# A change to a kernel

A Trainium2 kernel in Tile. Each change is traced through the code before it is run; then its result is given, and at the end why.

## The inputs

From the reference program:

~~~python
D_MODEL = 1024
BATCH = 1
SEQ = 2048
DEPTH = 1
D_INNER = D_MODEL
HEAD_DIM = 64
N_HEADS = D_INNER // HEAD_DIM
N_MIXERS = 2
GRID_W = 64
NA_ROWS = 8
NA_COLS = 16
NA_QBLOCK = 16
NA_KBLOCK = NA_QBLOCK + NA_COLS
DIL_PAIRS = ((128, 1), (512, 4), (2048, 16))
N_DIL_GROUPS = len(DIL_PAIRS)
RMS_EPS = 1e-6
NEG_INF = -1e30
kernel_name = "hybrid_natten_dilated_encoder"
_drawn_inputs = setup_inputs
def setup_inputs(seed: int = 0) -> dict:
    key = jax.random.key(seed)
    ks = jax.random.split(key, 10)
    f32 = jnp.float32
    n_in_a = 4 * D_INNER
    n_in_b = (3 * N_DIL_GROUPS + 1) * D_INNER
    return {
        "x": jax.random.normal(ks[0], (BATCH, SEQ, D_MODEL), f32),
        "norm_0": 1.0 + 0.02 * jax.random.normal(ks[1], (D_MODEL,), f32),
        "w_in_0": jax.random.normal(ks[2], (D_MODEL, n_in_a), f32) * D_MODEL ** -0.5,
        "rpb_0": 0.02 * jax.random.normal(ks[3], (N_HEADS, 2 * NA_ROWS - 1, 2 * NA_COLS - 1), f32),
        "w_out_0": jax.random.normal(ks[4], (D_INNER, D_MODEL), f32) * D_INNER ** -0.5,
        "norm_1": 1.0 + 0.02 * jax.random.normal(ks[5], (D_MODEL,), f32),
        "w_in_1": jax.random.normal(ks[6], (D_MODEL, n_in_b), f32) * D_MODEL ** -0.5,
        "w_out_1": jax.random.normal(ks[7], (D_INNER, D_MODEL), f32) * D_INNER ** -0.5,
        "norm_f": 1.0 + 0.02 * jax.random.normal(ks[8], (D_MODEL,), f32),
    }
def setup_inputs(seed=0):
    import zlib
    import numpy as np
    out = dict(_drawn_inputs(seed))
    spreads = {}
    factors = {'norm_0': 8.0, 'rpb_0': 24.106, 'norm_f': 8.985}
    for name, (base, spread) in spreads.items():
        noise = np.random.default_rng([zlib.crc32(name.encode()), seed]).standard_normal(out[name].shape)
        drawn = base * np.exp(spread * noise) if base else spread * noise
        out[name] = __import__('jax').numpy.asarray(drawn.astype(out[name].dtype))
    for name, factor in factors.items():
        out[name] = (out[name] * factor).astype(out[name].dtype)
    return out
~~~

## The kernel

This version passes the check below. Parts that the changes do not touch are left out, as marked.

~~~python
from contextlib import ExitStack
from types import SimpleNamespace
import numpy as np
import concourse.bass as bass
import concourse.tile as tile
from concourse import mybir
from concourse._compat import with_exitstack
from concourse.masks import make_identity
F32 = mybir.dt.float32
F32R = mybir.dt.float32r
BF16 = mybir.dt.bfloat16
I32 = mybir.dt.int32
AF = mybir.ActivationFunctionType
OP = mybir.AluOpType
PSUM = bass.MemoryType.PSUM
DRAM = bass.MemoryType.DRAM
S, D, H, HD = 2048, 1024, 16, 64
# ... lines 18 to 32 left out
FIRST = [0, 0, 1, 2, 3, 4, 5, 6]
# ... lines 34 to 36 left out
def bias_tables(rpb):
    out = []
    for t, (u0, u1) in enumerate(TYPE_ROWS):
        T = (0, 1, 3)[t]
        got = []
        for G in (1, 0):
            qr, col, strip, kr, c = np.ogrid[T * 8:T * 8 + 8, :8, :WIDE[G], T * 8 + u0:T * 8 + u1, :8]
            half = []
            for g in GROUPS[G]:
# ... lines 46 to 51 left out
                half.append(np.where(ok, b, np.float32(NEG)).reshape(NP, 2, 64, -1))
            got.append(np.concatenate(half, axis=2).transpose(0, 2, 1, 3).reshape(NP, 128, -1))
# ... lines 54 to 56 left out
    at, n = {}, 0
# ... lines 58 to 65 left out
def build(ctx, tc, x, xr, xt, wg, bias, w_out, n0, nf, out):
# ... lines 67 to 74 left out
    vsd = {f: dram.tile([4, 128, 512], F32, name=f"vsd{f}") for f in ("S1", "S4")}
    vsp = {f: dram.tile([4, 2, 128, 512], F32, name=f"vsp{f}") for f in ("S2", "S3")}
    vu1 = dram.tile([4, 128, 512], F32, name="vu1")
    wod = {f: dram.tile([128, 4, 2, 512], F32, name=f"wod{f}") for f in ("T1", "T2", "T3", "T4")}
# ... lines 79 to 89 left out
    def vh(shape, dt, nm):
# ... lines 91 to 93 left out
        return vhalf.pop(0)
# ... lines 95 to 98 left out
    mp = pool("mp", 10)
# ... lines 100 to 103 left out
    lp = pool("lp", 1)
    ev = pool("ev", 8)
# ... lines 106 to 110 left out
    z = ev([128, 512], BF16, "z")
    nc.vector.memset(z, 0.0)
    zp = bank(512, "zp")
    for _ in range(8):
# ... lines 115 to 125 left out
    def rsqrt(y, m, n):
# ... lines 127 to 129 left out
        nc.vector.tensor_scalar(y.bitcast(I32), h, -1, 0x5F3759DF, op0=OP.mult, op1=OP.add)
        for _ in range(3):
            nc.vector.tensor_tensor(a, y, y, OP.mult)
            nc.vector.scalar_tensor_tensor(a, a, -0.5, m, op0=OP.mult, op1=OP.mult)
            nc.vector.scalar_tensor_tensor(y, a, 1.5, y, op0=OP.add, op1=OP.mult)
    hh, hl = {}, {}
    rb = {}
# ... lines 137 to 140 left out
        kind, a, b = it
# ... lines 142 to 149 left out
    def use_item(it):
        kind, a, b = it
        state["event"] = clock[0]
        t = raws.pop(it)
# ... lines 154 to 183 left out
    def stats(c):
        ss = rows.pop(c)
        m = tiny.tile([128, 8], F32, name="m")[:, :4]
        nc.vector.tensor_tensor(m, ss[:, 0:8:2], ss[:, 1:8:2], OP.add)
        nc.vector.tensor_scalar(m, m, 1.0 / D, EPS, op0=OP.mult, op1=OP.add)
        rsqrt(rt[:, 4 * c:4 * c + 4], m, 4)
        if c < 2:
            nc.vector.tensor_scalar(rth[:, 4 * c:4 * c + 4], rt[:, 4 * c:4 * c + 4], 0.5, None, op0=OP.mult)
    dgs = {}
    def diagonal(c):
        dg = ev([128, 512], F32, "dg")
        for i in range(4):
            nc.vector.tensor_scalar(dg[:, i * 128:(i + 1) * 128], ident, rt[:, 4 * c + i:4 * c + i + 1], None,
                                    op0=OP.mult)
        dgs[c] = h, l = ev([128, 512], F32R, "dgh"), ev([128, 512], F32R, "dgl")
        nc.scalar.activation(h, dg, AF.Copy)
        nc.vector.tensor_tensor(l, dg, h.bitcast(F32), OP.subtract)
    def spread_rstd(c):
        p = bank(512, "prb")
        h, l = dgs.pop(c)
        nc.tensor.matmul(p, onesr, h, start=True, stop=False)
        nc.tensor.matmul(p, onesr, l, start=False, stop=True)
        rb[c] = rbp([128, 512], F32, "rb")
        if c < 2:
            nc.scalar.activation(lay("k", rb[c]), of("k", p), AF.Copy)
        else:
            nc.scalar.activation(rb[c], p, AF.Copy)
    def reorder_rstd(c):
        t = rbp([128, 512], F32, "rb")
        nc.scalar.activation(t.rearrange("p (s r c) -> p s r c", r=8, c=8),
                             rb[c].rearrange("p (r s c) -> p s r c", s=8, c=8), AF.Copy)
        rb[c] = t
# ... lines 216 to 221 left out
    for n, (k, j, ph, c) in enumerate(halves):
# ... lines 223 to 227 left out
    for n, (k, j, ph, c) in enumerate(halves):
# ... lines 229 to 241 left out
    def may_use(it):
        kind, a, b = it
        d = state["done_halves"]
        if kind == "w":
# ... lines 246 to 248 left out
            return sum(1 + (KINDS["v"] <= t[0] < KINDS["g"]) for t in live | {tiles_(a, b)}) <= 8
        if kind == "x":
            return sum(last_use["x", i] >= d for i in {i[2] for i in items[:state["used"]] if i[0] == "x"} - {b}) < 2
# ... lines 252 to 254 left out
    def load_ahead():
        while state["loaded"] < min(len(items), state["used"] + AHEAD):
# ... lines 257 to 259 left out
    def consume(n, asked=False, turn=False):
        for _ in range(n):
# ... lines 262 to 271 left out
    def need(it):
        while it in items[state["used"]:]:
# ... lines 274 to 281 left out
    def store(key, lag, f):
        n = len(later)
        while n and later[n - 1][0] > clock[0] + lag:
            n -= 1
        later.insert(n, (clock[0] + lag, key, f))
    def due(n):
        clock[0] += n
        while later and later[0][0] <= clock[0]:
            later.pop(0)[2]()
    written = set()
    def must(*keys):
        assert all(k in written for k in keys), keys
        for n in range(len(later) - 1, -1, -1):
            if later[n][1] in keys:
                for _ in range(n + 1):
                    later.pop(0)[2]()
                break
    def evac(kind, hp, c, p, then):
        tmp = ev([128, 512], F32, "tmp")
        nc.vector.tensor_tensor(lay(kind, tmp), of(kind, p), lay(kind, rb[c]), OP.mult)
        then.append(lambda: give(kind, hp, c, tmp))
    def give(kind, hp, c, t, bank_=False):
        while sum(e[1][0] in "kqg" for e in later) > 1:
            later.pop(0)[2]()
        s = slice(c * 512, c * 512 + 512)
        written.add((kind, hp, c))
        to, at = (lambda o: lay(kind, o), of(kind, t)) if bank_ else (lambda o: o, t)
        if kind == "g":
            sg = ev([128, 512], F32, "sg")
            nc.scalar.activation(to(sg), at, AF.Tanh, scale=0.5)
            nc.vector.scalar_tensor_tensor(to(sg), to(sg), 1.0, at, op0=OP.add, op1=OP.mult)
            store(("g", hp, c), 12, lambda: nc.sync.dma_start(sgd[hp][:, s], sg))
            return
        if bank_:
            t = ev([128, 512], F32, kind)
            nc.scalar.activation(to(t), at, AF.Copy, scale=HD ** -0.5 if kind == "q" else 1.0)
        elif kind == "q":
            nc.scalar.activation(t, t, AF.Copy, scale=HD ** -0.5)
        store((kind, hp, c), 12, lambda: nc.sync.dma_start((qd if kind == "q" else kd)[hp][:, s], t))
# ... lines 321 to 331 left out
            nc.tensor.matmul(p, wh[w, b][:, cols], hl[k, c], start=False, stop=False)
            yield 1
            nc.tensor.matmul(p, wl[w, b][:, cols], hh[k, c], start=False, stop=(k == NK - 1))
            if k % 4 == 3 and n == last_use["w", w]:
                freed.add((*w, b))
            yield 1
        return p
    def evac_v(u, t, p):
        v = ev([128, 512], F32, "v")
        nc.scalar.activation(v, p, AF.Copy, scale=rth[:, t:t + 1] if t < 8 else 0.5)
        dst = vd[u].rearrange("h n d -> n h d")[t * 128:t * 128 + 128]
        written.add(("v", u, t))
        store(("v", u, t), 8, lambda: nc.sync.dma_start(dst, v.rearrange("p (h d) -> p h d", h=4)))
    order7 = (1, 6, 2, 7, 5, 4, 3)
    uses = {1: ("A11", "B11"), 2: ("A12", "B21"), 3: ("S4", "B22"), 4: ("A22", "T4"),
            5: ("S1", "T1"), 6: ("S2", "T2"), 7: ("S3", "T3")}
    quarter = {"A11": 0, "A12": 1, "A21": 2, "A22": 3}
    def seven_products(us, c0, X1, also):
# ... lines 350 to 356 stand in the diff
            b = 512 * quarter[f]
            nc.sync.dma_start(A[n, f], wg[KINDS[k] + j, :, b:b + 512])
        def form(n, P):
            src = A[n, uses[P][0]]
            F[n, P] = t = wp([128, 2, 512], F32R, "f")
            nc.scalar.activation(t[:, 0], src, AF.Copy)
            nc.vector.tensor_tensor(t[:, 1], src, t[:, 0].bitcast(F32), OP.subtract)
        def sum_(n, f):
            a, b, o = {"S1": ("A21", "A22", OP.add), "S2": ("S1", "A11", OP.subtract),
                       "S3": ("A11", "A21", OP.subtract), "S4": ("A12", "S2", OP.subtract)}[f]
            A[n, f] = xp([128, 512], F32, "s") if f in ("S1", "S2") else A[n, {"S3": "A21", "S4": "A12"}[f]]
            nc.vector.tensor_tensor(A[n, f], A[n, a], A[n, b], o)
        def product(n, P):
            if P in (1, 6, 5):
                B[n, P] = bank(512, "pp")
                for Q in {1: (2,), 6: (7, 4), 5: (3,)}[P]:
                    B[n, Q] = B[n, P]
            x, t = X1[uses[P][1]], F.pop((n, P))
            for k in range(4):
                c = slice(k * 128, k * 128 + 128)
                for m in range(3):
                    nc.tensor.matmul(B[n, P], t[:, int(m == 2), c], x[k][int(m == 1)],
                                     start=P in (1, 6, 5) and k == 0 and m == 0, stop=k == 3 and m == 2,
                                     skip_group_check=True)
                    due(1)
        def keep(n, home=None):
            kind = us[n][0]
            U[n, 1] = home or ep([128, 512], F32, "p1")
            nc.scalar.activation(lay(kind, U[n, 1]), of(kind, B[n, 1]), AF.Copy)
        def add(n, i, P):
            kind = us[n][0]
            U[n, i] = xp([128, 512], F32, "u")
            nc.vector.tensor_tensor(lay(kind, U[n, i]), of(kind, B[n, P]), lay(kind, U[n, 1]), OP.add)
        def out_(n, a, c, P, u, then):
# ... lines 391 to 399 stand in the diff
                for f in ("A21", "A22", "A11"):
                    load_w(n + 2, f)
            if j == 0 and n + 1 <= last:
                load_w(n + 1, "A12")
            while made[0] < len(seq) and made[0] <= i + lead:
                form(*seq[made[0]])
                made[0] += 1
            f = {0: "S1", 1: "S2", 2: "S3", 4: "S4"}.get(j)
            if f and n + 1 <= last:
                sum_(n + 1, f)
        def after(n, P, then):
            kind, j = us[n]
            if P == 1:
                keep(n)
            elif P == 6:
                add(n, "2", 6)
            elif P == 2:
                if c0 == 0:
                    evac(kind, 2 * j, c0, B[n, 2], then)
                else:
                    then.append(lambda kind=kind, j=j, p=B[n, 2]: give(kind, 2 * j, c0, p, True))
            elif P == 7:
                add(n, "3", 7)
            elif P == 5:
                out_(n, 1, c0 + 1, 5, U[n, "3"], then)
            elif P == 4:
                out_(n, 1, c0, 4, U[n, 1], then)
            elif P == 3:
                out_(n, 0, c0 + 1, 3, U[n, "2"], then)
        def run():
            then = []
            for i, (n, P) in enumerate(seq):
                product(n, P)
                now, then = then, []
                after(n, P, then)
                for f in now:
                    f()
                ahead(i)
# ... lines 438 to 444 stand in the diff
        return g0[:, r:r + 1]
    def load_x(c0, f, k, to, cols=slice(0, 512)):
        r, c = int(f[1]) - 1, int(f[2]) - 1 + c0
        nc.sync.dma_start(to[:, cols], xt[(4 * r + k) * 128:(4 * r + k + 1) * 128, c * 512 + cols.start:c * 512 + cols.stop])
    def normed(f, c, k, t):
        nc.vector.scalar_tensor_tensor(t, t, gain(f, k), rb[c], op0=OP.mult, op1=OP.mult)
    def split_to(h, l, t, scale):
        if scale is None:
            nc.scalar.activation(h, t, AF.Copy)
            nc.vector.tensor_tensor(l, t, h.bitcast(F32), OP.subtract)
        else:
            nc.scalar.activation(h, t, AF.Copy, scale=scale)
            nc.vector.scalar_tensor_tensor(l, t, scale, h.bitcast(F32), op0=OP.mult, op1=OP.subtract)
    VR, W = {}, {}
    def load_v0(u, a, b, t=None, cols=slice(0, 512), by=nc.sync):
        key = u, a, b
        if key not in VR:
            VR[key] = t or raw([128, 512], F32, "raw")
        o = 512 * b
        by.dma_start(VR[key][:, cols], wg[KINDS["v"] + 2 * u + a, :, o + cols.start:o + cols.stop])
    def split_v(u, a, b, ks=(0, 1), by=None, fresh=True):
        t = VR[u, a, b].rearrange("p (k c) -> p k c", c=256)
        if ks[0] == 0 and (a == 0 if by is None else a == 1) and fresh:
# ... lines 468 to 470 left out
        if by is None:
# ... lines 472 to 484 left out
    w_of = {1: ((0, 0), (0, 1)), 2: ((0, 2), (0, 3)), 3: (("S4", 0), ("S4", 1)), 4: (("A22", 0), ("A22", 1)),
            5: (("S1", 0), ("S1", 1)), 6: (("S2", 0), ("S2", 1)), 7: (("S3", 0), ("S3", 1))}
    def load_s(q, *js):
        for j in js:
            if q in vsp:
# ... lines 490 to 492 left out
                for i, t in enumerate(W[q, b]):
# ... lines 494 to 496 left out
            nc.sync.dma_start(t, wg[KINDS["v"] + 2 + j % 2, :, 1024 + 512 * (j // 2):1536 + 512 * (j // 2)] if q == "A22" else vsd[q][j])
    def split_s(q, *js):
        for j in js:
# ... lines 500 to 503 left out
            split_to(h, l, VR.pop((q, j)).rearrange("p (k c) -> p k c", c=256), None)
    def part_of_values(p, X, P, i):
        o = slice(i * 128, i * 128 + 128)
        for k in range(4):
            x, w = X[uses[P][1]][k], [a[:, k % 2] for a in W[w_of[P][k // 2]]]
            for m, (a, b) in enumerate(((x[0], w[0]), (x[0], w[1]), (x[1], w[0]))):
# ... lines 510 to 512 left out
    def stage_one():
        us = [("k", j) for j in range(4)] + [(k, j) for j in range(4) for k in "qg"]
        X1 = {f: [(xs([128, 512], F32R, "h"), xs([128, 512], F32R, "l")) for _ in range(4)]
              for f in ("B11", "B21", "B22")}
        spot = mkp([128, 3, 512], F32, "spot")
        land = {f: [p([128, n], F32, "land")[:, :512] for _ in range(4)]
                for f, p, n in (("x22", xp, 512), ("x11", vh, 512))}
        land["x12"] = [rbp([128, 512], F32, "land") for _ in range(2)] + [kp([128, 960], F32, "land")[:, :512] for _ in range(2)]
        sixth = sixths()
        land["x21"] = [spot[:, k] for k in range(3)] + [lp([128, 512], F32, "land")]
        slots = {"T1": [(xs, 512)] * 8, "T2": [(mp, 512)] * 8, "T3": [(sp, 512)] * 2 + sixth,
                 "T4": [(mp, 512)] * 2 + [(qp, 512)] * 2 + [(vh, 512)] * 4}
        def load(f, *ks):
            for k in ks:
                load_x(0, f, k, land[f][k])
        def split(f, t, ks, scale=None):
            for k in ks:
                if f[0] == "T":
                    X1.setdefault(f, []).append(tuple(place_of(a) for a in slots[f][2 * k:2 * k + 2]))
                split_to(*X1[f][k], land[t][k], gain(scale, k) if isinstance(scale, str) else scale)
        rows_in = {}
        def load_rows(c, hs, p):
            for h in hs:
                t, j = 4 * c + h // 2, h % 2
                rows_in[t, j] = p([128, 512], F32, "row")
                nc.sync.dma_start(rows_in[t, j], xr[t * 128:t * 128 + 128, 512 * j:512 * j + 512])
        def square_rows(c, hs):
            for h in hs:
                t, j = 4 * c + h // 2, h % 2
                square(t, j, rows_in.pop((t, j)))
        VS = {}
        def value_rows(j):
            spot = mkp([128, 3, 512], F32, "vs")
            homes = [spot[:, k] for k in range(3)] + [kp([128, 960], F32, "vs")[:, :512]]
            a, b = j % 2, j // 2
            for f, u, h in (("A21", 1, 0), ("A22", 1, 2), ("A11", 0, 0), ("A12", 0, 2)):
                VS[f] = homes.pop()
                o = 512 * (b + h)
                nc.sync.dma_start(VS[f], wg[KINDS["v"] + 2 * u + a, :, o:o + 512])
        def value_sum(j, f):
            a, b, to, o = {"S1": ("A21", "A22", "A22", OP.add), "S3": ("A11", "A21", "A21", OP.subtract),
                           "S2": ("S1", "A11", "A11", OP.subtract), "S4": ("A12", "S2", "A12", OP.subtract)}[f]
# ... lines 555 to 558 left out
        def value_split(j, f):
            h, l = ev([128, 512], F32R, "vsh"), ev([128, 512], F32R, "vsl")
            split_to(h, l, VS[f], None)
            for i, s in enumerate((h, l)):
# ... lines 563 to 567 left out
        def square_more(m):
            for j, t in enumerate(more_rows.pop(m)):
                square(8 + m, j, t)
        E, C = 6, 42
# ... lines 572 to 575 left out
        seven = seven_products(us, 0, X1, None)[2]
        made = [0]
        def forms(to):
            while made[0] <= min(to, len(seq) - 1):
                seven.form(*seq[made[0]])
                made[0] += 1
        todo = {}
        def on(i, f, *a):
            todo.setdefault(i, []).append((f, a))
        then = []
        def step(i):
            n, P = seq[i]
            seven.product(n, P)
            now, then[:] = then[:], []
            if i >= 2 * E:
                seven.after(n, P, then)
            elif P == 1:
                seven.keep(n, kp([128, 960], F32, "p1")[:, :512] if n > 3 else accs[n - 2] if n > 1 else None)
            for f in now:
                f()
            for f, a in todo.pop(i, ()):
                f(*a)
        def first_values(k, ts=(0, 1, 2, 3)):
            x = X1["B%d1" % (k // 4 + 1)][k % 4]
            h, l = W[0, k // 2][0][:, k % 2], W[0, k // 2][1][:, k % 2]
            for m, (a, b) in enumerate(((x[0], h), (x[0], l), (x[1], h))):
# ... lines 602 to 607 left out
        def sums(*ks):
            for k in ks:
                a, b, c = land["x11"][k], land["x12"][k], land["x22"][k]
                nc.scalar.activation(b, b, AF.Copy, scale=gain("x12", k))
                nc.vector.scalar_tensor_tensor(c, c, gain("x22", k), b, op0=OP.mult, op1=OP.subtract)
                nc.vector.scalar_tensor_tensor(b, a, gain("x11", k), b, op0=OP.mult, op1=OP.subtract)
                nc.vector.scalar_tensor_tensor(a, a, gain("x11", k), c, op0=OP.mult, op1=OP.add)
        def sums4(*ks):
            for k in ks:
                d = land["x21"][k]
                nc.vector.scalar_tensor_tensor(d, d, gain("x21", k), land["x11"][k], op0=OP.mult, op1=OP.subtract)
        def first_out(n):
            kind, j = us[n]
            evac(kind, 2 * j, 0, seven.B[n, 2], then)
        parts_ = slice(0, 256), slice(256, 512)
        load_v0(0, 0, 0, cols=parts_[0], by=nc.scalar)
        load_x(0, "x11", 0, land["x11"][0], parts_[0])
        nc.scalar.activation(onesr, ones, AF.Copy)
        load_v0(0, 1, 0, cols=parts_[0])
        load_x(0, "x11", 0, land["x11"][0], parts_[1])
        load_v0(0, 0, 0, cols=parts_[1])
        load_v0(0, 1, 0, cols=parts_[1])
        load("x11", 1)
        for j in range(2):
            for a in range(2):
                load_v0(0, a, 1, cols=parts_[j])
            load("x11", 2 + j)
        for n in range(2):
            seven.load(n, "A11", qp)
        for a in range(2):
            load_v0(0, a, 2)
        load("x21", 0, 1)
        for k in range(4):
            if k == 0:
                for h in range(2):
                    if h == 0:
                        split_v(0, 1, 0, (0,), nc.vector)
                    split_to(*(t[:, parts_[h]] for t in X1["B11"][0]), land["x11"][0][:, parts_[h]], gain("x11", 0))
                    if h == 0:
                        split_v(0, 0, 0, (0,), fresh=False)
                    first_values(0, (2 * h, 2 * h + 1))
                continue
            b, i = divmod(k, 2)
            split_v(0, 0, b, (i,))
            split_v(0, 1, b, (i,))
            split("B11", "x11", (k,), "x11")
            if k == 1:
                for a in range(2):
                    load_v0(0, a, 3)
                load("x21", 2, 3)
                for n in (2, 3):
                    seven.load(n, "A11", sp)
                for j in range(4):
                    load("x12", j)
                    load("x22", j)
            first_values(k)
        forms(1)
# ... lines 665 to 670 stand in the diff
            nc.sync.dma_start(vu1[t], u)
        load_rows(0, range(8), mp)
# ... lines 673 to 681 stand in the diff
        for n in (2, 3):
# ... lines 683 to 763 stand in the diff
            for f in ("A21", "A22", "A11"):
                on(b + d[0], seven.load, n, f)
            on(b + d[1], seven.load, n, "A12")
            for i, f in zip(d[2:], ("S1", "S2", "S3", "S4")):
                on(b + i, seven.sum, n, f)
        for c in range(2):
            on(32, reorder_rstd, c)
        on(33, first_out, 4)
        on(34, first_out, 5)
        for m in range(8):
            on(C + 5 * m, ask_rows, m)
            on(C + 5 * m + 4, square_more, m)
            if m % 4 == 3:
                on(C + 5 * m + 4, stats, 2 + m // 4)
        for j in range(4):
            on(C + 9 * j, value_rows, j)
            for d, f in ((3, "S1"), (4, "S3"), (5, "S2"), (6, "S4")):
                on(C + 9 * j + d, value_sum, j, f)
            for d, f in ((7, "S3"), (8, "S2")):
                on(C + 9 * j + d, value_split, j, f)
# ... lines 784 to 788 left out
        def load_next(f):
            if f == "x11":
                spot2 = mkp([128, 3, 512], F32, "spot")
                L2[f] = [spot2[:, k] for k in range(3)] + [lp([128, 512], F32, "land")]
            else:
                L2[f] = [(xp if f == "x21" else vh)([128, 512], F32, "land") for _ in range(4)]
            for k in range(4):
                load_x(2, f, k, L2[f][k])
        def norm(f, *ks):
            for k in ks:
                normed(f, 2, k, L2[f][k])
        def split2(f, x, *ks):
            for k in ks:
                X2.setdefault(f, []).append((xs([128, 512], F32R, "h"), xs([128, 512], F32R, "l")))
                split_to(*X2[f][k], L2[x][k], None)
        N = len(seq)
        on(N - 8, load_u1)
        on(N - 6, diagonal, 2)
        on(N - 5, load_s, "S2", 0, 1)
        on(N - 4, spread_rstd, 2)
        on(N - 4, load_s, "S2", 2, 3)
        on(N - 3, load_s, "S3", 0, 1)
        on(N - 3, load_next, "x11")
        on(N - 2, diagonal, 3)
        on(N - 2, load_s, "S1", 0, 1, 2, 3)
# ... lines 814 to 820 stand in the diff
            nc.scalar.activation(v, v, AF.Copy, scale=rth[:, t:t + 1])
            dst = vd[u].rearrange("h n d -> n h d")[t * 128:t * 128 + 128]
            written.add(("v", u, t))
            store(("v", u, t), 8, lambda: nc.sync.dma_start(dst, v.rearrange("p (h d) -> p h d", h=4)))
        def late_value(P, i):
            if P in (6, 5):
                VB[P, i] = bank(512, "pv")
                for Q in {6: (7, 4), 5: (3,)}[P]:
                    VB[Q, i] = VB[P, i]
            p = VB[P, i]
            part_of_values(p, X1, P, i)
            if P in (6, 7):
                U = U2 if P == 6 else U3
                U[i] = (ev if P == 6 else xp)([128, 512], F32, "u%d" % P)
                nc.vector.tensor_tensor(U[i], p, U1[i], OP.add)
            else:
                give_v(int(P != 3), i if P == 4 else 4 + i, p, {5: U3, 4: U1, 3: U2}[P][i])
        plan = {
            (6, 0): [(load_next, "x21"), (spread_rstd, 3)],
            (6, 1): [(norm, "x11", 0, 1)],
            (6, 2): [(norm, "x11", 2, 3)],
            (6, 3): [(split2, "B11", "x11", 0, 1)],
            (7, 0): [(split_s, "S1", 0, 1)],
            (7, 1): [(split_s, "S1", 2, 3), (load_s, "A22", 0, 1)],
            (7, 2): [(split2, "B11", "x11", 2, 3), (load_s, "A22", 2, 3)],
            (7, 3): [(norm, "x21", 0, 1)],
            (5, 0): [(split_s, "A22", 0, 1), (load_s, "S4", 0, 1)],
            (5, 1): [(split_s, "A22", 2, 3), (load_s, "S4", 2, 3)],
            (5, 2): [(norm, "x21", 2, 3)],
            (5, 3): [(split2, "B21", "x21", 0, 1)],
            (4, 0): [(split_s, "S4", 0, 1), (load_v0, 0, 0, 0), (load_v0, 0, 1, 0)],
            (4, 1): [(split_s, "S4", 2, 3), (load_v0, 0, 0, 1), (load_v0, 0, 1, 1)],
            (4, 2): [(split2, "B21", "x21", 2, 3)],
            (4, 3): [],
            (3, 0): [(split_v, 0, 0, 0), (split_v, 0, 1, 0), (load_next, "x12"), (load_v0, 0, 0, 2), (load_v0, 0, 1, 2)],
# ... lines 856 to 867 left out
    def stage_two():
        x12, x11, x21 = L2["x12"], L2["x11"], L2["x21"]
        x22 = [xp([128, 512], F32, "land") for _ in range(4)]
        sixth = sixths()
        for k in range(4):
            load_x(2, "x22", k, x22[k])
        slots = {"T2": [(mp, 512)] * 8,
                 "T3": [(sp, 512)] * 2 + sixth[:5] + [(qp, 512)],
                 "T4": [(vh, 512)] * 4 + [(mp, 512)] * 2 + [sixth[5], (lp, 512)]}
        OW = {}
        def out_rows(k):
            def g():
                if k % 2:
                    spot = mkp([128, 3, 512], F32, "ow")
                    homes = [spot[:, i] for i in range(3)]
                else:
                    homes = [rbp([128, 512], F32, "ow") for _ in range(2)]
                homes += [kp([128, 960], F32, "ow")[:, :512] for _ in range(4 - len(homes))]
                for q, (r_, c_) in quarters.items():
                    OW[q] = homes.pop()
                    nc.sync.dma_start(OW[q], w_out[(4 * r_ + k) * 128:(4 * r_ + k + 1) * 128, c_ * 512:c_ * 512 + 512])
            return g
        def out_sum(k, f):
            def g():
                a, b = {"T1": ("B12", "B11"), "T3": ("B22", "B12"), "T2": ("B22", "B11"), "T4": ("B21", "B22")}[f]
                o = OW[{"T1": "B11", "T3": "B12", "T2": "B22", "T4": "B21"}[f]]
                nc.vector.tensor_tensor(o, OW[a], OW[b], OP.subtract)
            return g
        def out_split(k, f):
            def g():
                o = OW[{"T1": "B11", "T3": "B12", "T2": "B22", "T4": "B21"}[f]]
                h, l = ev([128, 512], F32R, "oh"), ev([128, 512], F32R, "ol")
                split_to(h, l, o, None)
                for i, s in enumerate((h, l)):
# ... lines 902 to 906 left out
        for k in range(4):
            n = 2 * k - 8
            for i, f in enumerate([out_rows(k), None, *o(k, "+1", "=1", "+3", "=3", "+2", "=2", "+4", "=4")]):
# ... lines 910 to 927 left out
        ahead, run, _ = seven_products(units_two, 2, X2, also)
        U1, U2, U3, B = {}, {}, {}, {}
        def half(to, ps, u):
            nc.vector.scalar_tensor_tensor(to, ps, 0.5, u, op0=OP.mult, op1=OP.add)
        def give_v(u, t, ps, add):
            v = ev([128, 512], F32, "v")
# ... lines 934 to 937 left out
        def values_product(P, i):
            if P in (1, 6, 5):
                B[P, i] = bank(512, "pv")
                for Q in {1: (2,), 6: (7, 4), 5: (3,)}[P]:
                    B[Q, i] = B[P, i]
            ps = B[P, i]
            part_of_values(ps, X2, P, i)
            if P == 1:
                U1[i] = ep([128, 512], F32, "u1") if i < 2 else kp([128, 960], F32, "u1")[:, :512]
                nc.scalar.activation(U1[i], ps, AF.Copy, scale=0.5)
            elif P == 2:
                evac_v(0, 8 + i, ps)
            elif P == 6:
                U2[i] = ev([128, 512], F32, "u2")
# ... lines 952 to 961 left out
        T3, T2 = {}, {}
# ... lines 963 to 965 left out
        def sum3(*ks):
            for k in ks:
                T3[k] = xs([128, 512], F32, "t3")
                nc.vector.tensor_tensor(T3[k], x22[k], x12[k], OP.subtract)
        def sum2(*ks):
            for k in ks:
                T2[k] = xs([128, 512], F32, "t2")
                nc.vector.tensor_tensor(T2[k], x11[k], T3[k], OP.add)
        def sum1(*ks):
            for k in ks:
                nc.vector.tensor_tensor(x12[k], x12[k], x11[k], OP.subtract)
        def sum4(*ks):
            for k in ks:
                nc.vector.tensor_tensor(x21[k], x21[k], T2[k], OP.subtract)
        def form(f, x, *ks):
            for k in ks:
# ... lines 982 to 985 left out
                X2.setdefault(f, []).append((h, l))
                split_to(h, l, x[k], None)
        all4 = (0, 1, 2, 3)
        plan = {
            (1, 0): [(split_v, 0, 0, 2), (split_v, 0, 1, 2)],
            (1, 1): [(split_v, 0, 0, 3), (split_v, 0, 1, 3), (norm, "x12", x12, *all4)],
            (1, 2): [(norm, "x22", x22, *all4)],
            (1, 3): [(sum3, *all4), (load_s, "S2", 0, 1)],
            (2, 0): [(sum2, *all4), (load_s, "S2", 2, 3)],
            (2, 1): [(form, "T2", T2, 0, 1)],
            (2, 2): [(form, "T2", T2, 2, 3)],
            (2, 3): [(form, "B22", x22, *all4), (load_s, "S3", 0, 1)],
            (6, 0): [(form, "T3", T3, 0, 1), (load_s, "S3", 2, 3)],
            (6, 1): [(form, "T3", T3, 2, 3), (load_s, "S1", *all4)],
            (6, 2): [(sum4, *all4)],
            (6, 3): [(sum1, *all4)],
            (7, 0): [(form, "T1", x12, 0, 1)],
            (7, 1): [(split_s, "S1", 0, 1)],
            (7, 2): [(split_s, "S1", 2, 3), (form, "T1", x12, 2, 3)],
            (7, 3): [(load_s, "A22", *all4)],
            (5, 0): [(form, "T4", x21, 0)],
            (5, 1): [(form, "T4", x21, 1), (split_s, "A22", 0, 1)],
            (5, 2): [(form, "T4", x21, 2), (split_s, "A22", 2, 3), (load_s, "S4", *all4)],
            (5, 3): [(form, "T4", x21, 3)],
            (4, 0): [(split_s, "S4", 0, 1)],
            (4, 1): [(split_s, "S4", 2, 3), (ahead, -9, -1), (ahead, -8, -1)],
# ... lines 1012 to 1023 left out
        X2["B12"] = X2["T1"]
# ... lines 1025 to 1030 left out
    def projections():
        for n, (kind, j, ph, c) in enumerate(halves):
            state["half"] = n
            w = (KINDS[kind] + j, ph)
            for a in range(2):
# ... lines 1036 to 1047 left out
                give(kind, 2 * j + a, c, p, True)
# ... lines 1049 to 1082 left out
    def load_bias(p, ty):
        n = (TYPE_ROWS[ty][1] - TYPE_ROWS[ty][0]) * 8
        a = sum(BIAS[:ty])
        fs = []
        for w in (3 * n, 3 * n, 4 * n):
            t = mp([128, 512], F32, "em")[:, :w]
            EM.setdefault((p, ty), []).append(t)
            fs.append(lambda t=t, a=a, w=w: nc.sync.dma_start(t, bias[p, :, a:a + w]))
# ... lines 1091 to 1095 left out
    def scores(i, between=None):
# ... lines 1097 to 1100 left out
        R = (r1 - r0) * 8
        for C in cs:
            pst = [bank(R * WIDE[C], f"s{s}") for s in range(2)]
            for h, g in enumerate(GROUPS[C]):
                c0 = 8 * FIRST[g]
                for s in range(2):
                    a = slice(s * 64, s * 64 + 64)
                    nc.tensor.matmul(pst[s][h * 64:h * 64 + 64], qt[a, g * 64:g * 64 + 64],
                                     kt[a, :r1 - r0, c0:c0 + 8 * WIDE[C]].rearrange("p r (s c) -> p s r c", c=8),
                                     start=True, stop=True)
            got.append((C, pst))
        ST[i] = st = tiny.tile([128, 12], F32, name="st")
        for j, (C, pst) in enumerate(got):
            X[i, C] = [xp([128, 512], F32, f"x{s}")[:, :R * WIDE[C]] for s in range(2)]
            for s in range(2):
                o = 2 * j + s
                nc.vector.tensor_tensor_reduce(X[i, C][s], pst[s], EM[p, ROW_TYPE[T]][C > 0][s], -1.0, 1e38,
# ... lines 1118 to 1120 left out
            for s in range(2):
                o = 2 * j + s
                nc.scalar.activation(X[i, C][s], X[i, C][s], AF.Exp, bias=st[:, o:o + 1], scale=-1.0,
                                     accum_out=st[:, 4 + o:5 + o])
    def normalise(i, both=False, between=None):
        st = ST.pop(i)
        nc.vector.reciprocal(st[:, 8:12], st[:, 4:8])
        for j, C in enumerate(pairs[i][2]):
            for s in range(2):
                o = 8 + 2 * j + s
                if both and j:
                    nc.vector.tensor_scalar(X[i, C][s], X[i, C][s], st[:, o:o + 1], None, op0=OP.mult)
                else:
                    nc.gpsimd.tensor_scalar(X[i, C][s], X[i, C][s], st[:, o:o + 1], 1.0, op0=OP.mult, op1=OP.mult)
# ... lines 1135 to 1137 left out
    def turns(m):
# ... lines 1139 to 1150 left out
        group = {g: C for C in range(4) for g in GROUPS[C]}
        lists = [sorted((group[g] // 2, n, s, strip, g) for (s, strip, g), n in spots.items() if n % 2 == h) for h in range(2)]
        for two in zip(*lists):
            for h, (late_, n, s, strip, g) in enumerate(two):
# ... lines 1155 to 1163 left out
    def values(m):
# ... lines 1165 to 1169 left out
        for C in range(4):
            X.pop((2 * m + C // 2, C))
# ... lines 1172 to 1178 left out
        og = ev([128, 512], F32, "og")
        nc.vector.tensor_tensor(og, o, SG.pop((p, T)), OP.mult)
        def keep():
# ... lines 1182 to 1184 left out
        store(("og", p, T), 4, keep)
    late = {}
    def late_loads():
        for j in range(2):
            nc.sync.dma_start(accs[j], bass.AP(tensor=nf.tensor, offset=nf.offset + 512 * j,
                                               ap=[[0, 128], [1, 512]]))
            store(("nf", j), 36, lambda j=j: nc.scalar.activation(accs[j], accs[j], AF.Copy, scale=float(D) ** 0.5 * NF_SCALE))
        late["nf"] = accs
    RES, G, Y = {}, {}, {}
    tiles = S // 128
# ... lines 1195 to 1215 left out
    def add_rows(n, j, ps):
        xr = RES.pop((n, j))
# ... lines 1218 to 1220 left out
        y, st = (raw if j and n < 3 else ev)([128, 512], F32, "y"), Y[n][1]
        Y[n][0][j] = y
        if n == tiles - 1:
# ... lines 1224 to 1226 left out
            for k, s in enumerate(cut):
                to = st[:, (j if k == 0 else 5):(j if k == 0 else 5) + 1]
                nc.scalar.activation(xr[:, s], y[:, s], AF.Square, scale=0.5 ** 0.5, accum_out=to)
# ... lines 1230 to 1234 left out
            w = ev([128, 512], F32, "yw")
            nc.vector.scalar_tensor_tensor(w, y, 0.5 ** 0.5 / NF_SCALE, late["nf"][j], op0=OP.mult, op1=OP.mult)
# ... lines 1237 to 1240 left out
        def square():
            nc.scalar.activation(xr, y, AF.Square, scale=0.5 ** 0.5, accum_out=st[:, j:j + 1])
            squared[0] += 1
            if n == tiles - 2:
                w = Y[n][0][j] = ev([128, 512], F32, "yw")
                nc.vector.scalar_tensor_tensor(w, y, 0.5 ** 0.5 / NF_SCALE, late["nf"][j], op0=OP.mult, op1=OP.mult)
        store(("y", n, j), 5, square)
    def finish(n):
        y, st = Y[n]
        h, r, a = st[:, 2:3], st[:, 3:4], st[:, 4:5]
        def root():
            if n == tiles - 1:
                nc.scalar.activation(h, st[:, 5:6], AF.Sqrt, bias=st[:, 7:8], scale=1.0)
                nc.vector.reciprocal(r, h)
                return
            if n >= PLAIN:
# ... lines 1257 to 1259 left out
                if n < tiles - 2:
                    nc.vector.tensor_scalar(r, r, 0.5 ** 0.5 / NF_SCALE, None, op0=OP.mult)
# ... lines 1262 to 1264 left out
            nc.vector.tensor_scalar(r.bitcast(I32), a.bitcast(I32), -1, 0x5EDFFFF9, op0=OP.mult, op1=OP.add)
            nc.vector.scalar_tensor_tensor(a, r, h, r, op0=OP.mult, op1=OP.mult)
            nc.vector.scalar_tensor_tensor(r, a, 0.5 * ROOT[1], r, op0=OP.subtract, op1=OP.mult)
            nc.vector.scalar_tensor_tensor(a, r, h, r, op0=OP.mult, op1=OP.mult)
            nc.vector.scalar_tensor_tensor(a, a, 10 / (3 * ROOT_K), a, op0=OP.subtract, op1=OP.mult)
            nc.vector.scalar_tensor_tensor(r, a, 5 / ROOT_K ** 2, r, op0=OP.add, op1=OP.mult)
        def scale():
            if n >= tiles - 2:
                nc.scalar.activation(y[0], y[0], AF.Copy, scale=r)
                nc.vector.tensor_scalar(y[1], y[1], r, None, op0=OP.mult)
            else:
                for j in range(2):
                    nc.vector.scalar_tensor_tensor(y[j], y[j], r, late["nf"][j], op0=OP.mult, op1=OP.mult)
# ... lines 1278 to 1281 left out
        if ended[0]:
            store(("y", n), 12, root)
            store(("y", n), 12 if n == tiles - 2 else 24, scale)
            store(("y", n), 44, send)
        else:
            roots.append((clock[0] + 8, n, root, scale, send))
    roots, rooted = [], []
    ended = [False]
    def run_roots(most=99):
        while roots and most and (roots[0][0] <= clock[0] or ended[0]):
            most -= 1
            _, n, root, scale, send = roots.pop(0)
            root()
            rooted.append((n, scale, send))
    def run_scales():
        while rooted:
            n, scale, send = rooted.pop(0)
            scale()
# ... lines 1300 to 1302 left out
    for k, (n, j) in enumerate(turns_):
        place.setdefault(n, k)
    ready = dict(loaded=2, split=1, res=RES_EARLY)
    def rows_due():
        n = ready["split"]
        return (n < ready["loaded"] and "turn" in ready and place[n] <= ready["turn"] + 3 and now() - late["loaded_at"][n] >= 40 \
                and sum(1 if hasattr(g, "rearrange") else 2 for g in G.values()) <= 6)
    def split_rows():
        n = ready["split"]
        if rows_due():
            split_og(n)
            ready["split"] += 1
            return True
    def outputs():
# ... lines 1317 to 1320 left out
        def ahead(k, i=0):
# ... lines 1322 to 1328 left out
            n = ready["split"]
            ready["turn"] = k
            if ended[0] and n < ready["loaded"] and place[n] <= k + 2 and now() - loaded_at[n] >= 28:
                split_og(n)
                ready["split"] += 1
        for k, (n, j) in enumerate(turns_):
            while n >= ready["loaded"]:
# ... lines 1336 to 1338 left out
            while n >= ready["split"]:
                split_og(ready["split"])
                ready["split"] += 1
            p = bank(512, "po")
            who = {slot(n // 4, q): q for q in range(NP)}
            for i in range(NK):
                gh, gl = G[n][i]
                q = who[i]
                while (q, j) not in woh:
# ... lines 1348 to 1357 left out
            while k >= ready["res"]:
# ... lines 1359 to 1364 left out
    A, F, B, U, R, T4 = {}, {}, {}, {}, {}, {}
    TF = {}
    plain_of = {"B11": (0, 0), "B21": (1, 0), "B22": (1, 1)}
    def land(where, homes):
        for (f, k, i), h in zip(where, homes):
            TF.setdefault(f, [[None, None] for _ in range(4)])[k][i] = h
            nc.sync.dma_start(h.bitcast(F32), wod[f][:, k, i])
    parts7 = [(f, k, i) for f in ("T3", "T1", "T4") for k in range(4) for i in range(2)]
    def land_first():
        spot = mkp([128, 3, 512], F32R, "t")
# ... lines 1375 to 1384 left out
    def load_rows_of(m, f, home=None):
# ... lines 1386 to 1447 left out
    def rows_by_seven():
        for f, (r, c) in plain_of.items():
            TF[f] = [(woh[4 * r + k, c], wol[4 * r + k, c]) for k in range(4)]
        E, LEAD = 3, 5
# ... lines 1452 to 1457 left out
        def on(i, f, *a):
            todo.setdefault(i, []).append((f, a))
# ... lines 1460 to 1610 left out
def kernel(**inputs):
# ... lines 1612 to 1630 left out
    args = [nc.dram_tensor(f"in_{n}_dram", a.shape, mybir.dt.from_np(a.dtype), kind="ExternalInput").ap()
            for n, a in arrays.items()]
    args.append(nc.dram_tensor("out_0_dram", (S, D), F32, kind="ExternalOutput").ap())
# ... lines 1634 to 1638 left out
~~~

## The check

Each version is built for the chip and then run in the instruction-level simulator with its race detector on. The run must end, and the outputs must be finite and agree with the reference within bounds. A version can fail by a data race, a semaphore race, a deadlock, NaN or inf, wrong values, a read of memory that it has not written, or a refusal by the build. The simulator fills memory that was never written with NaN and refuses most reads of bytes that still belong to an earlier tile. Tile gives a tile its slot at its first write; tiles of one tag take their slots in the order in which the code first writes them, while other ready work may be reordered; a deadlock over slots is found when the kernel is built.

## Change 1, to the kernel above

~~~diff
--- before.py
+++ after.py
@@ -350,7 +350,7 @@
         seq = [(n, P) for n in range(len(us)) for P in order7]
         last = len(us) - 1
         A, F, B, U = {}, {}, {}, {}
-        made = [0]
+        made, held = [0], []
         def load_w(n, f, home=raw):
             A[n, f] = home([128, 512], F32, "raw")
             k, j = us[n]
@@ -391,9 +391,17 @@
             kind, j = us[n]
             tmp = ev([128, 512], F32, "tmp")
             nc.vector.tensor_tensor(lay(kind, tmp), of(kind, B[n, P]), lay(kind, u), OP.add)
-            if c0 == 0:
-                nc.gpsimd.tensor_tensor(tmp, tmp, rb[c], OP.mult)
+            def scale():
+                if c0 == 0:
+                    nc.gpsimd.tensor_tensor(tmp, tmp, rb[c], OP.mult)
+            if c0 == 0 and c not in rb:
+                held.append(lambda: (scale(), give(kind, 2 * j + a, c, tmp)))
+                return
+            scale()
             then.append(lambda: give(kind, 2 * j + a, c, tmp))
+        def scale_held():
+            while held:
+                held.pop(0)()
         def ahead(i, lead=6):
             n, j = divmod(i, 7)
             if j == 5 and n + 2 <= last:
@@ -438,7 +446,7 @@
                 also(n - last, i - 7 * n)
             for f in then:
                 f()
-        parts = SimpleNamespace(load=load_w, form=form, sum=sum_, product=product, keep=keep, after=after, B=B)
+        parts = SimpleNamespace(load=load_w, form=form, sum=sum_, product=product, keep=keep, after=after, scale_held=scale_held, B=B)
         return ahead, run, parts
     def gain(f, k):
         r = 4 * (int(f[1]) - 1) + k
@@ -665,6 +673,8 @@
         split_v(0, 0, 2)
         split_v(0, 1, 2)
         split("B21", "x21", (0, 1), "x21")
+        for n in range(2):
+            seven.load(n, "A12")
         for t in range(4):
             u = ev([128, 512], F32, "u1v")
             nc.scalar.activation(u, ps[t], AF.Copy)
@@ -673,9 +683,6 @@
         step(0)
         split_v(0, 0, 3)
         split_v(0, 1, 3)
-        for n in range(2):
-            seven.load(n, "A12")
-        load_rows(1, range(4), ev)
         split("B21", "x21", (2, 3), "x21")
         step(1)
         forms(3)
@@ -683,81 +690,86 @@
             seven.load(n, "A12", sp)
         for n in (4, 5):
             seven.load(n, "A11")
+        load_rows(1, range(4), ev)
+        load_rows(1, range(4, 6), mp)
         for k in range(4, 8):
             first_values(k)
             split("B22", "x22", (k - 4,), "x22")
             sums(k - 4)
-            if k > 4:
-                forms((4, 5, 7)[k - 5])
-        square_rows(0, range(8))
+            if k == 5:
+                forms(5)
+            if k > 5:
+                square_rows(0, range(4 * k - 24, 4 * k - 20))
+        forms(7)
         stats(0)
         step(2)
         for n in (4, 5):
             seven.load(n, "A12", sp)
-        square_rows(1, range(4))
-        load_rows(1, range(4, 8), mp)
+        load_rows(1, range(6, 8), mp)
         step(3)
+        forms(9)
         for t in range(4):
             evac_v(0, t, ps[t])
-        forms(9)
-        diagonal(0)
-        split("T1", "x12", (0, 1), -1.0)
-        step(4)
         for n in range(2):
             for f in ("A21", "A22"):
                 seven.load(n, f)
+        diagonal(0)
+        step(4)
+        square_rows(1, range(4))
+        split("T1", "x12", (0, 1), -1.0)
+        step(5)
         split("T1", "x12", (2, 3), -1.0)
+        forms(11)
+        step(6)
+        for n in range(2):
+            for f in ("S1", "S2"):
+                seven.sum(n, f)
+        split("T2", "x11", (0, 1))
+        step(7)
+        split("T2", "x11", (2, 3))
         square_rows(1, range(4, 8))
-        stats(1)
-        step(5)
+        step(8)
         spread_rstd(0)
-        forms(11)
-        split("T2", "x11", (0, 1))
-        step(6)
-        split("T2", "x11", (2, 3))
-        diagonal(1)
+        forms(12)
+        step(9)
+        forms(13)
         first_out(0)
         first_out(1)
-        step(7)
-        seven.sum(0, "S1")
-        seven.sum(0, "S2")
+        stats(1)
+        step(10)
+        split("T3", "x22", (0, 1))
+        for n in range(2):
+            seven.sum(n, "S3")
+        forms(14)
         first_out(2)
-        step(8)
-        spread_rstd(1)
-        forms(12)
-        seven.sum(1, "S1")
-        seven.sum(1, "S2")
-        split("T3", "x22", (0, 1))
-        step(9)
-        forms(13)
+        step(11)
         split("T3", "x22", (2, 3))
+        forms(15)
         first_out(3)
-        step(10)
-        seven.sum(0, "S3")
-        seven.sum(1, "S3")
-        forms(14)
         def t4(*ks):
             sums4(*ks)
             split("T4", "x21", ks)
-        t4(0)
-        step(11)
-        t4(1)
-        forms(15)
-        on(12, t4, 2)
-        on(13, t4, 3)
+        for k in range(4):
+            on(12 + k, t4, k)
+        on(13, diagonal, 1)
+        on(15, spread_rstd, 1)
+        on(16, seven.scale_held)
         on(14, seven.sum, 0, "S4")
         on(16, seven.sum, 1, "S4")
         def ask_pair(a):
             spot = mkp([128, 3, 512], F32, "raw")
-            for n, f, home in ((a, "A21", spot[:, 0]), (a, "A22", spot[:, 1]), (a, "A11", spot[:, 2]), (a + 1, "A11", None)):
-                seven.load(n, f, lp if home is None else lambda *_, home=home: home)
+            for i, f in enumerate(("A21", "A22", "A11")):
+                seven.load(a, f, lambda *_: spot[:, i])
         for a in (2, 4):
             p, b = 5 * a + 2, a + 1
-            on(p + 3, ask_pair, a)
-            for i, n, f in ((4, b, "A21"), (4, b, "A22"), (5, a, "A12"), (6, b, "A12")):
-                on(p + i, seven.load, n, f)
-            for i, n, f in ((6, a, "S1"), (6, a, "S2"), (7, b, "S1"), (7, b, "S2"), (8, a, "S3"), (9, b, "S3"), (12, a, "S4"), (14, b, "S4")):
-                on(p + i, seven.sum, n, f)
+            d = (14, 13, 16, 17, 17, 16, 19, 20, 22, 24) if a == 2 else (23, 24, 26, 28, 25, 27, 28, 30, 32, 34)
+            on(d[0], ask_pair, a)
+            for f in ("A21", "A22", "A11"):
+                on(d[1], seven.load, b, f)
+            for i, n in ((2, a), (3, b)):
+                on(d[i], seven.load, n, "A12")
+            for i, n, f in ((4, a, "S1"), (4, a, "S2"), (5, b, "S1"), (5, b, "S2"), (6, a, "S3"), (7, b, "S3"), (8, a, "S4"), (9, b, "S4")):
+                on(d[i], seven.sum, n, f)
         for n in range(E, len(us)):
             b = C + 7 * (n - E)
             d = (-9, -6 if n == E else -7, -7, -6, -5, -3)
@@ -814,7 +826,7 @@
         on(N - 1, load_s, "S3", 2, 3)
         for i in range(2 * E, N):
             step(i)
-            forms(i + (4 if i < C - 8 else 5 if i < C - 5 else 6))
+            forms(i + (4 if i < 17 else 5 if i < 21 else 6))
         def give_v(u, t, p, add):
             v = ev([128, 512], F32, "v")
             nc.vector.tensor_tensor(v, p, add, OP.add)
~~~

### Trace

1. Hunks in order.
- `seven_products`: adds the list `held`.
- `out_`: the gpsimd multiply by `rb[c]` moves into `scale()`. When `c0 == 0 and c not in rb`, the multiply and `give` are parked, and `tmp` keeps its `ev` slot. `scale_held` drains the list.
- `parts`: exports `scale_held`.
- Prologue: the A12 loads of n = 0, 1 move earlier. `load_rows(1, ...)` is split between `ev` (4), `mp` (2) and `mp` (2). Forms, squares, stats, diagonals, spreads, T splits and sums move between steps 0 and 11.
- `todo` items: `t4` at 12 to 15, `diagonal(1)` at 13, `spread_rstd(1)` at 15, `scale_held` at 16.
- `ask_pair`: three weights of `a` go to one `mkp` tile, three of `b` to `raw`. `lp` is dropped, and the times come from table `d`.
- Main loop: the forms lead becomes 4, 5, 6 with borders 17 and 21.

2. Operands of the parked work. `held.append(lambda: (scale(), give(kind, 2 * j + a, c, tmp)))` closes over parameters and locals of one `out_` call, so later calls do not rebind them. `scale()` reads `rb[c]` when called. `nc.gpsimd.tensor_tensor(tmp, tmp, rb[c], OP.mult)` has only SBUF operands. The Trainium skill's PSUM page forbids GpSimd a PSUM operand; the PSUM read stays in the vector add. `reorder_rstd` runs only at 32, so a drain at 16 sees the layout that `spread_rstd` wrote for `c < 2`. Legal.

3. Is anything parked that is never drained, or drained before `rb[1]` exists? In `step`, `seven.after` runs before the `todo` list. `on(15, spread_rstd, 1)` therefore makes `rb[1]` at the end of step 15. A P = 5 product at or before 15 is parked; from 16 on it is not. `on(16, seven.scale_held)` drains after `rb[1]` exists. Closed by `rb[c] = rbp([128, 512], F32, "rb")`.

4. Order of `seq`. Lines 572 to 575 are left out. The sums bound it. In the earlier version S1 and S2 of pair 2 appear at 18 and 19, S3 at 20 and 21, S4 at 24 and 26, with forms at i + 4. That gives relative places of at least 0, 1, 2, 3, 6 and 8 in each ten-step pair (12 to 21, 22 to 31, 32 to 41).

5. New pair 2 against the new lead. i = 16 gives form 20 and i = 17 gives 22. S1 and S2 of n = 3 come at 16 and of n = 2 at 17, before `forms(22)` since `step(i)` precedes `forms`. S3 of n = 2 at 19 precedes form 24, and of n = 3 at 20 precedes form 25. S4 at 22 precedes form 28, and at 24 form 30. Every place matches step 4.

6. Pair 4 has lead 6. Sums at 25 precede form 31, at 27 form 33. S3 of n = 4 at 28 precedes form 34. S3 of n = 5 at 30 precedes form 36, one place later than the old bound of 35. Would `form(*seq[35])` at i = 29 miss `A[5, "S3"]`? Only if place 35 is (5, 7). The hidden `seq` decides. If relative place 3 is (a, 5), then step 15 is (0, 5), which is exactly the one that finds no `rb[1]` and is parked. The printed lines agree with that order but do not prove it. S4 at 32 and 34 precedes forms 38 and 40.

7. First pair. The S1 and S2 sums after step 6 precede `forms(12)`. S3 of both after step 10 precedes `forms(14)`. S4 at 14 and 16 precedes forms 18 and 20. T1 and T2 are complete before step 12, T3 after step 11. T4's last part is made at 15, so P = 4 must be at 16 or later. With places 12 to 15 as (0,6), (1,6), (0,7), (0,5) that holds.

8. Weights from table `d`. n = 3 is loaded at 13 and summed at 16; n = 2 at 14 and 17; n = 4 at 23 and 25; n = 5 at 24 and 27. A12 is loaded at 16, 17, 26, 28, before S4 at 22, 24, 32, 34. `lambda *_: spot[:, i]` is called inside the same trip, so i is 0, 1, 2. For n = 6 and above, i = 36 now reaches 42 whose A11 is loaded at 33; S2 at 36 precedes form 43 at 37. Closed.

9. The `mkp` tile. x21 parts 0 to 2 sit in it. `t4(2)` is put on 14 before `ask_pair` is, and list order holds, so its reads are traced before the new tile's first write. Part 3 is in `lp`, which `ask_pair` no longer takes. Closed.

10. `raw`. After `forms(9)` the live set is A12, A21, A22 of two n, plus A11 of 4 and 5 if unformed: at most 8, as before. At 13, A21 of 0 and probably of 1 has been formed, so three more loads stay within that count. The pool's size is not printed.

11. Squares, stats, readers. k = 6 gives rows 0 to 3 and k = 7 rows 4 to 7 of c = 0, then `stats(0)`. For c = 1, rows 0 to 3 are squared after step 4, 4 to 7 after step 7, then `stats(1)` after step 9, before `diagonal(1)` at 13. `evac_v` reads `rth` after `stats(0)`. `first_out(0)` comes after `spread_rstd(0)`. Closed.

12. PSUM banks. First outputs 4 and 5 hold two banks until 33 and 34. At 15, (0,6), (1,6) and (0,5) add three and `prb` one: 6 of 8. Around step 8, n = 0 to 4 plus `prb` make 6. Closed.

13. `ev`, 8 slots. Four rows of c = 1 are live until after step 4, and `evac_v` takes four more. `diagonal(0)` then wants three, while the v stores and the row squares are traced later, in and after step 4. Is this a cycle? `dg` waits for a v store or a square. A v store needs only `v` and its place on the sync queue, where the loads ahead need `raw` slots already freed by `forms(9)` and `mp` slots freed by the c = 0 squares. A square needs its row. The v stores do not need `dg`, so the wait ends.

14. `mp`, 10 slots. Rows 0 take 8 and rows 1 (4, 5) take 2: exactly 10. Rows 1 (6, 7) follow the c = 0 squares. T2 parts 0 to 2 take 6 beside 4 live rows: 10. Part 3 needs two more, and `square_rows(1, range(4, 8))` is traced after `split("T2", "x11", (2, 3))`. The squares depend on the row loads, not on T2, and hold their slots already. Tile may take them as ready work while part 3 waits. A strict trace order on one engine would close a cycle, but the order is not strict. `square` itself is left out, so a scratch tile there cannot be excluded.

15. `wp` and `xp`. Forms outstanding reach 6, the lead the later loop already uses. S1 and S2 of the first pair overlap the four x22 tiles: 8, as before. At 16 and 17 the U tiles of the running pair are traced before the new sums. No cycle appears.

16. Weighing. No missing name, unwritten read or wrong value follows from the printed lines. The riskiest new access is T2's last part in `mp`, closed by the readiness of the later squares; next come the `ev` slots of `diagonal(0)` and form 35 in the hidden `seq`. Should it fail, a slot deadlock at the build is the likeliest. The forecast is a pass.

Verdict before the run: it passes the check (chance of passing: 69 in 100).

### Result

The version deadlocked.

~~~text
DeadlockException: Deadlock detected!
Tile t_732 (needed by I-734, InstActivation from kernel.py::461) is waiting for a slot of tag 'mp' of pool 'mp' (bufs=10); all of that tag's slots are held by row_452, row_454, row_584, row_586, t_708, t_709, t_712, t_713, t_728, t_729.
If the tiles on a line above must be live at the same time, raise bufs= for their tag or give some of them another tag.
  line 1646, in kernel: with tile.TileContext(nc) as tc:
~~~

## Trying a fix

Step 14 counted it and wrongly trusted reordering. Slots: `row_452` to `row_586` are the four unsquared rows, `t_708` to `t_729` T2 parts 0 to 2; `t_732`, part 3's first half, finds all ten taken. Tracing the squares before the T2 split frees four.

~~~diff
--- before.py
+++ after.py
@@ -727,6 +727,6 @@
         split("T2", "x11", (0, 1))
         step(7)
+        square_rows(1, range(4, 8))
         split("T2", "x11", (2, 3))
-        square_rows(1, range(4, 8))
         step(8)
         spread_rstd(0)
~~~

Four rows and T2 parts 0 and 1 make 8 slots; the squares then release four, so parts 2 and 3 bring the count to 8 of 10. The squares need only loaded rows. The trace had already reached the end of the kernel, so a missing sum for form 35 is excluded. What remains is a deadlock in another pool, `ev` or `sp`, or a fault seen only in the run; a pass is more likely. Chance of passing: 77 in 100.

The patched version passed the check.

The run confirms that tracing the four squares before T2's parts 2 and 3 removes the deadlock; the patched version was not run on a chip. The patch cures the fault for the check. It gives up only the later place the change chose for those squares, behind the second T2 split; the rest of the change stays. Before `split("T2", "x11", (0, 1))` the squares would likewise precede the crowded request. Why the late squares were not pulled forward is not shown. The body of `square` is left out, so the sentence above that the squares need only loaded rows was inferred and not read from the code.

## Why change 1 failed

A tile's first write waits while all `bufs` slots of its tag are held; the message states this. If the reads that free a slot are traced only after the request that needs it, the build ends only when Tile takes them ahead of that request. Tracing them first removes that dependence. The kernel before the change had `square_rows(1, range(4, 8))` in front of both T2 splits, so T2's eight tiles had room.

On a chip. The build stops while the instructions are being ordered, so no program exists and nothing reaches a chip.

The trace in hindsight. Step 14 counted correctly, then closed on "Tile may take them as ready work while part 3 waits". That "may" was taken as a promise, which nothing printed supports. The step even wrote that a strict order "would close a cycle", and still discounted it.

Step 16 ranked this place first but called it "closed by the readiness of the later squares" and forecast a pass. Its other two doubts, the `ev` slots of `diagonal(0)` and form 35, stand unchanged in the patched version, which passed, so they are no fault in the check. By the count in step 13, `diagonal(0)` also asks for `ev` slots whose releases are traced later, so a late release does not always deadlock; it is only not assured.

To carry over. When a change moves the last reader of tiles past new first writes in the same slot pool, add up the tiles held at that point in code order. If the sum exceeds `bufs`, do not rely on a later release being pulled forward.
